# A change to a kernel

A Trainium2 kernel in Tile. Each change is traced through the code before it is run; then its result is given, and at the end why.

## The inputs

From the reference program:

~~~python
D_MODEL = 1024
BATCH = 1
SEQ = 1024
DEPTH = 1
N_META = 16
BLOCK = 128
LEAD_PAD = BLOCK - N_META
SB_HEAD_DIM = 64
SB_WIDTH = D_MODEL // 2
SB_HEADS = SB_WIDTH // SB_HEAD_DIM
HG_HEAD_DIM = 128
HG_WIDTH = D_MODEL - SB_WIDTH
HG_HEADS = HG_WIDTH // HG_HEAD_DIM
MIX_WIDTH = SB_WIDTH + HG_WIDTH
IN_SPLITS = [SB_WIDTH, SB_WIDTH, SB_WIDTH, HG_WIDTH, HG_WIDTH, HG_WIDTH, HG_WIDTH]
IN_PROJ_WIDTH = sum(IN_SPLITS)
N_GROUPS = 4
EXPERTS_PER_GROUP = 8
N_EXPERTS = N_GROUPS * EXPERTS_PER_GROUP
TOP_K_IN_GROUP = 2
EXPERT_FF = D_MODEL // 2
MOE_BLOCK = 128
EPS = 1e-6
kernel_name = 'hymba_stickbreak_hgrn2_hier_moe'
_drawn_inputs = setup_inputs
def setup_inputs(seed: int = 0) -> dict:
    key = jax.random.key(seed)
    ks = jax.random.split(key, 18)
    f32 = jnp.float32
    def nrm(k, shape, scale):
        return jax.random.normal(k, shape, f32) * scale
    return {
        'x': nrm(ks[0], (BATCH, SEQ, D_MODEL), 1.0),
        'meta_tokens': nrm(ks[1], (N_META, D_MODEL), 1.0),
        'lb_logits': nrm(ks[2], (DEPTH + 1, HG_WIDTH), 0.1).at[-1].add(2.0),
        'g_mix': 1.0 + nrm(ks[3], (DEPTH, D_MODEL), 0.02),
        'w_in': nrm(ks[4], (DEPTH, D_MODEL, IN_PROJ_WIDTH), D_MODEL ** -0.5),
        'sb_gain': 1.0 + nrm(ks[5], (DEPTH, SB_WIDTH), 0.02),
        'hg_gain': 1.0 + nrm(ks[6], (DEPTH, HG_WIDTH), 0.02),
        'w_out': nrm(ks[7], (DEPTH, MIX_WIDTH, D_MODEL), MIX_WIDTH ** -0.5),
        'g_ffn': 1.0 + nrm(ks[8], (DEPTH, D_MODEL), 0.02),
        'w_router_group': nrm(ks[9], (DEPTH, D_MODEL, N_GROUPS), D_MODEL ** -0.5),
        'b_router_group': nrm(ks[10], (DEPTH, N_GROUPS), 0.01),
        'w_router_expert': nrm(ks[11], (DEPTH, D_MODEL, N_EXPERTS), D_MODEL ** -0.5),
        'b_router_expert': nrm(ks[12], (DEPTH, N_EXPERTS), 0.01),
        'w_expert_gate': nrm(ks[13], (DEPTH, N_EXPERTS, D_MODEL, EXPERT_FF), D_MODEL ** -0.5),
        'w_expert_up': nrm(ks[14], (DEPTH, N_EXPERTS, D_MODEL, EXPERT_FF), D_MODEL ** -0.5),
        'w_expert_down': nrm(ks[15], (DEPTH, N_EXPERTS, EXPERT_FF, D_MODEL), EXPERT_FF ** -0.5),
        'g_final': 1.0 + nrm(ks[16], (D_MODEL,), 0.02),
    }
def setup_inputs(seed=0):
    import zlib
    import numpy as np
    out = dict(_drawn_inputs(seed))
    spreads = {}
    factors = {'hg_gain': 2.984,
     'b_router_group': 12.435,
     'b_router_expert': 13.881,
     'g_final': 8.188,
     'sb_gain': 3.586,
     'g_ffn': 2.886}
    for name, (base, spread) in spreads.items():
        noise = np.random.default_rng([zlib.crc32(name.encode()), seed]).standard_normal(out[name].shape)
        drawn = base * np.exp(spread * noise) if base else spread * noise
        out[name] = __import__('jax').numpy.asarray(drawn.astype(out[name].dtype))
    for name, factor in factors.items():
        out[name] = (out[name] * factor).astype(out[name].dtype)
    return out
~~~

## The kernel

This version passes the check below. Parts that the changes do not touch are left out, as marked.

~~~python
from contextlib import ExitStack
import concourse.bass as bass
import concourse.tile as tile
from concourse import mybir
from concourse._compat import with_exitstack
F32 = mybir.dt.float32
F32R = mybir.dt.float32r
BF16 = mybir.dt.bfloat16
I32 = mybir.dt.int32
U32 = mybir.dt.uint32
AF = mybir.ActivationFunctionType
ALU = mybir.AluOpType
AX = mybir.AxisListType
PSUM = bass.MemoryType.PSUM
DRAM = bass.MemoryType.DRAM
P = 128
T = 1024
M = 16
W = M + T
NT = T // P
D = 1024
KD = D // P
EPS = 1e-6
def bcast(ap, n):
    return bass.AP(tensor=ap.tensor, offset=ap.offset, ap=[[0, P], [1, n]])
@with_exitstack
def kernel_body(
# ... lines 28 to 43 left out
    w_expert_up: bass.AP,
    w_expert_down: bass.AP,
    g_final: bass.AP,
    out: bass.AP,
):
    nc = tc.nc
# ... lines 50 to 52 left out
    def pool(name, bufs, side="left", **kw):
        return tc.tile_pool(name=name, bufs=bufs, side=side, reuse_waits="tile", **kw)
    const = ctx.enter_context(pool("const", 1))
    dram = ctx.enter_context(tc.tile_pool(name="dram", bufs=1, space=DRAM))
    psum = ctx.enter_context(tc.tile_pool(name="psum", bufs=2, space=PSUM))
    def after(first, then):
        tc.add_manual_dep(then.ins, first.ins.name, mybir.DependencyInfo(mybir.DependencyClass.Sync, mybir.DependencyReason.DATA), reason="pace")
    def bank(tag):
        return psum.tile([P, 512], F32, name=tag, tag=tag)
    def bank4(tag):
        return bank(tag).rearrange("p (a b) -> p a b", b=P)
    ones = const.tile([P, P], F32, name="ones")
    nc.vector.memset(ones, 1.0)
    ident = const.tile([P, P], F32, name="ident")
    nc.gpsimd.affine_select(ident, ones, pattern=[[1, P]], compare_op=ALU.is_equal, fill=0.0,
                            base=0, channel_multiplier=-1)
    small = const.tile([P, 18], F32, name="small")
    nc.vector.memset(small[:, 0:1], 0.0)
    nc.vector.memset(small[:, 1:17], -0.5)
    zero, mhalf = small[:, 0:1], small[:, 1:17]
    nc.scalar.activation(small[:, 17:18], zero, AF.Sigmoid)
    def mixed_rows(i, n):
        return mixed[i // 4].rearrange("(u p) d -> p u d", p=P)[:, i % 4:i % 4 + n, :]
    def rstd_of(pl, ss, n, count, tag, eng=nc.vector, **kw):
        np_ = ss.shape[0]
        v = pl.tile([P, 2, n], F32, name=tag, tag=tag, **kw)
        eng.tensor_scalar(v[:np_, 0, :], ss, 1.0 / count, EPS, op0=ALU.mult, op1=ALU.add)
        nc.gpsimd.tensor_tensor(v[:np_, 1, :], v[:np_, 0, :], mhalf[:np_, :n], op=ALU.pow)
        return v[:, 1, :]
    NE, NG, EG, C = 32, 4, 8, 104
    rt = ctx.enter_context(pool("rt", 1))
    iota = rt.tile([P, P], F32, name="iota")
    nc.gpsimd.iota(iota, pattern=[[1, P]], base=0, channel_multiplier=0, allow_small_or_imprecise_dtypes=True)
    tokb = rt.tile([P, NT], F32, name="tokb")
    nc.gpsimd.iota(tokb, pattern=[[P, NT]], base=-T, channel_multiplier=1, allow_small_or_imprecise_dtypes=True)
    eid = rt.tile([P, NT, 2], F32, name="eid")
    rank = rt.tile([P, NT, 2], F32, name="rank")
    gate = rt.tile([P, NT, 2], F32, name="gate")
    tab = rt.tile([P, 2, NE], F32, name="tab")
    idx = rt.tile([P, NE], I32, name="idx")
    cnt = rt.tile([P, NE], F32, name="cnt")
    mixed = [dram.tile([4 * P, D], F32, name=f"mixed{i}") for i in range(2)]
    mrows = dram.tile([T, D], F32, name="mrows")
    a_ctx, m_ctx, h_ctx, w_ctx = ExitStack(), ExitStack(), ExitStack(), ExitStack()
    apool = a_ctx.enter_context(pool("apool", 1, side="right"))
    aH = apool.tile([P, KD, W], F32R, name="aH")
    aL = apool.tile([P, KD, W], F32R, name="aL")
    mc = m_ctx.enter_context(pool("mc", 1))
    FULL = [(0, 346), (346, 348), (694, 346)]
    START = [(0, 272), (272, 384), (656, 384)]
    REAL = [(M, 512), (M + 512, 512)]
# ... lines 104 to 107 left out
    gm = att.tile([P, NT + 1, 4, 64], F32, name="gm", tag="av", bufs=1).rearrange("p a b c -> p (a b c)")[:, :D]
    def load_rows(i):
        n = M if i < 0 else P
        xt = att.tile([P, W], F32, name="xt", tag=("beta1", "keep")[i % 2], bufs=2)[:n, :D]
        nc.sync.dma_start(xt, meta_tokens if i < 0 else x2[P * i:P * i + P])
        return xt
    def norm_rows(i, xt):
        n = M if i < 0 else P
        c0 = 0 if i < 0 else M + P * i
        ss = att.tile([P, 1], F32, name="xss")[:n]
        xn = att.tile([P, W], F32, name="xn", tag=("kh", "kl")[i % 2])[:n, :D]
# ... lines 119 to 129 left out
    def merge(*streams, until=None):
        live = list(streams)
        while live:
            st = min(live, key=lambda q: q[0])
            try:
                ns = next(st[1])
                st[0] = max(q[0] for q in live) + 1e-3 if ns is None else st[0] + ns / st[2]
            except StopIteration:
                live.remove(st)
                if st is until:
                    return
# ... lines 141 to 144 left out
    def load_block():
        col = next(blocks, None)
        if col is not None:
            at = (att, dict(tag="qs")) if raws else (wp, dict(bufs=1))
            raws.append((col, at[0].tile([P, KD, P], F32, name="wraw", **at[1])))
            nc.sync.dma_start(raws[-1][1], w_in_k[:, :, col:col + P])
    def split_block(eng=nc.vector):
        if raws:
            col, raw = raws.pop(0)
            hi = wp.tile([P, KD, P], F32R, name="whi")
            nc.scalar.activation(hi, raw, AF.Copy)
            lo = wp.tile([P, KD, P], F32R, name="wlo")
            eng.tensor_tensor(lo, raw, hi.bitcast(F32), op=ALU.subtract)
            halves.append((col, hi, lo))
    def project_chunk(hi, lo, c0, n, evac, at=None):
        ps = bank("pj")
        for k in range(KD):
            nc.tensor.matmul(ps[:, :n], lhsT=hi[:, k], rhs=aH[:, k, c0:c0 + n], start=k == 0, stop=False)
            nc.tensor.matmul(ps[:, :n], lhsT=hi[:, k], rhs=aL[:, k, c0:c0 + n], start=False, stop=False)
            nc.tensor.matmul(ps[:, :n], lhsT=lo[:, k], rhs=aH[:, k, c0:c0 + n], start=False, stop=k == KD - 1)
            if k == KD // 2 - 1:
                if at is not None:
                    at()
                yield 12 * 0.42 * n
        evac(c0, n, ps[:, :n])
        yield 12 * 0.42 * n
    def project(col, chunks, evac):
        got, hi, lo = halves.pop(0)
        assert got == col
        load_block()
        for ci, (c0, n) in enumerate(chunks):
            yield from project_chunk(hi, lo, c0, n, evac, split_block if ci == 1 else None)
# ... lines 177 to 191 left out
    wmeta = mc.tile([P, 2 * P], F32R, name="wmeta")
    nc.gpsimd.memset(wmeta.bitcast(F32), 0.0)
    sbg = mc.tile([P, 512], F32, name="sbg")
    hgg = mc.tile([P, 512], F32, name="hgg")
    def pair_tiles():
        QS = [att.tile([P, T], F32R, name=f"qs{h}", tag="qs") for h in range(2)]
        KH = [att.tile([P, W], F32R, name=f"kh{h}", tag="kh") for h in range(2)]
        KL = [att.tile([P, W], F32R, name=f"kl{h}", tag="kl") for h in range(2)]
        V = att.tile([P, NT + 1, 4, 64], F32R, name="av", bufs=1)
        return QS, KH, KL, V
    def pair_project(pr, QS, KH, KL, V, between):
        vs = stg.tile([P, NT + 1, P], F32, name="stg").rearrange("p a b -> p (a b)")
        def ev_v(c0, n, ps):
            nc.scalar.activation(vs[:, c0:c0 + n], ps, AF.Copy)
        def ev_k(c0, n, ps):
            for h in range(2):
                a, b = slice(64 * h, 64 * h + 64), slice(64 - 64 * h, 128 - 64 * h)
                c = slice(c0, c0 + n)
                nc.scalar.activation(KH[h][a, c], ps[a], AF.Copy)
                nc.vector.tensor_sub(KL[h][a, c], ps[a], KH[h][a, c].bitcast(F32))
                nc.scalar.activation(KH[h][b, c], ps[a], AF.Copy)
                nc.vector.tensor_copy(KL[h][b, c], KL[h][a, c].bitcast(F32))
        def ev_q(c0, n, ps):
            c = slice(c0 - M, c0 - M + n)
            for h in range(2):
                a, b = slice(64 * h, 64 * h + 64), slice(64 - 64 * h, 128 - 64 * h)
                nc.scalar.activation(QS[h][a, c], ps[a], AF.Copy)
                nc.vector.tensor_sub(QS[h][b, c], ps[a], QS[h][a, c].bitcast(F32))
# ... lines 220 to 242 left out
    def pair_attend(pr, QS, KH, KL, V, stored=None):
        beta = {}
        def weights(i, h):
            S = M + P * (i + 1)
            nch = -(-S // 512)
            cut = [(c * S // nch) // 2 * 2 for c in range(nch)] + [S]
            bt = beta[i, h] = att.tile([P, W - P * (1 - i % 2)], F32, name=f"beta{i % 2}", bufs=2)
            keep = att.tile([P, W + 1], F32, name="keep", bufs=2)
# ... lines 251 to 268 left out
        def turn_meta(p, h):
            pt = bank4("tr")
            for u in range(2):
                nc.tensor.transpose(pt[:M, u, :], beta[2 * p + u, h][:, 0:M], ident)
            t = wmeta.rearrange("p (u t) -> p u t", u=2)
            hi, lo = t[64 * h:64 * h + M], t[64 * h + 32:64 * h + 32 + M]
            nc.scalar.activation(hi, pt[:M, 0:2], AF.Copy)
            nc.vector.tensor_sub(lo, pt[:M, 0:2], hi.bitcast(F32))
        def turn(p, h, g):
            pt = bank4("tr")
            n = 3 if g == p else 4
            for q, (s, u) in enumerate(((0, 0), (0, 1), (1, 1)) if g == p else ((0, 0), (0, 1), (1, 0), (1, 1))):
                c = M + P * (2 * g + s)
                nc.tensor.transpose(pt[:, q, :], beta[2 * p + u, h][:, c:c + P], ident)
            hi = att.tile([P, 4, P], F32R, name="wH", bufs=2)
            lo = att.tile([P, 4, P], F32R, name="wL", bufs=2)
            nc.scalar.activation(hi[:, :n], pt[:, :n], AF.Copy)
            nc.vector.tensor_sub(lo[:, :n], pt[:, :n], hi[:, :n].bitcast(F32))
            return hi, lo
        def finish(o4, i0, G):
            o8 = o4[:, :G, :].rearrange("p b (h d) -> p (b h) d", d=64)
            y = att.tile([P, 2 * G, 64], F32, name="oy", bufs=1)
            nc.scalar.activation(y, o8, AF.Square)
            ss = att.tile([P, 8], F32, name="oss")
# ... lines 293 to 301 left out
        def mix(p, h, o, g, hi, lo):
            for t in (hi, lo):
                for s in range(2):
                    c, w = (slice(0, 2 * P), slice(2 * s, 2 * s + 2)) if s == 0 or g < p else (slice(P, 2 * P), slice(2, 3))
                    nc.tensor.matmul(o[:, c], lhsT=V[:, 2 * g + s + 1, 2 * h:2 * h + 2], rhs=t[:, w],
                                     start=g == 0 and s == 0 and t is hi, stop=False)
        pending, turning = iter(()), []
        units = [(p, h) for p in range(NT // 2) for h in range(2)]
        def turn_out(p, oT):
            nonlocal pending
            o4 = bank4("o")
            for u in range(2):
                nc.tensor.transpose(o4[:, u, :], oT[:, P * u:P * u + P], ident)
            pending = finish(o4, 2 * p, 2)
            next(pending)
# ... lines 317 to 319 left out
        for n, (p, h) in enumerate(units):
# ... lines 321 to 343 left out
            if h == 0:
                oT = att.tile([P, 2 * P], F32, name="oT", bufs=1)
# ... lines 346 to 360 left out
    lbt = mc.tile([8, P], F32, name="lbt")
# ... lines 362 to 364 left out
    lbs = mc.tile([P, 4, 4], F32, name="lbs")
# ... lines 366 to 371 left out
    scT = hgp.tile([P, NT, P], F32, name="scT")
    def make_masks(last):
        for B in (1, 2, 4, 8, 16):
            n = 64 // B
            m = mc.tile([P, n, B], F32, name=f"mask{B}")
# ... lines 377 to 381 left out
            if B in (4, 16):
                low = mc.tile([P, n, B], F32, name=f"low{B}")
# ... lines 384 to 387 left out
    def head_tiles():
        Q2 = hgp.tile([P, NT, 192], F32, name="Q2", tag="Q2")
        F = hgp.tile([P, W], F32, name="F", tag="F")
        kR = hgp.tile([P, W], F32, name="kR")
        V = hgp.tile([P, NT + 1, P], F32, name="hv")
        return Q2, F, kR, V
    def head_project(hd, Q2, F, kR, V):
        st = stg.tile([P, NT + 1, P], F32, name="stg").rearrange("p a b -> p (a b)")
        def ev_f(c0, n, ps):
            c = slice(c0, c0 + n)
            nc.scalar.activation(F[:, c], ps, AF.Sigmoid)
            nc.scalar.activation(kR[:, c], ps, AF.Sigmoid, scale=-1.0)
            nc.gpsimd.tensor_scalar(F[:, c], F[:, c], lbc[:, hd:hd + 1], lb[:, hd:hd + 1], op0=ALU.mult, op1=ALU.add)
            nc.gpsimd.tensor_scalar(kR[:, c], kR[:, c], lbc[:, hd:hd + 1], 1.0, op0=ALU.mult, op1=ALU.mult)
        def ev_i(c0, n, ps):
            nc.scalar.activation(st[:, c0:c0 + n], ps, AF.Copy)
        def ev_q(c0, n, ps):
            s = hgp.tile([P, 520], F32, name="hsg", tag="hsg", bufs=2)[:, :512]
            nc.scalar.activation(s, ps, AF.Sigmoid)
            c = (c0 - M) // P
            nc.vector.tensor_tensor(Q2[:, c:c + 4, 0:P], ps.rearrange("p (c t) -> p c t", t=P),
                                    s.rearrange("p (c t) -> p c t", t=P), op=ALU.mult)
# ... lines 410 to 448 left out
    def head_gate(hd, G):
        def ev_g(c0, n, ps):
            s = hgp.tile([P, 520], F32, name="hsg", tag="hsg", bufs=2)[:, :512]
            nc.scalar.activation(s, ps, AF.Sigmoid)
            nc.vector.tensor_tensor(s, ps, s, op=ALU.mult)
            c = (c0 - M) // P
            pt = bank4("tr")
            for u in range(4):
                nc.tensor.transpose(pt[:, u, :], s[:, P * u:P * u + P], ident)
            nc.vector.tensor_tensor(G[:, c:c + 4, :], pt, hgg[:, None, P * hd:P * hd + P].to_broadcast([P, 4, P]), op=ALU.mult)
        yield from project(3072 + P * hd, REAL, ev_g)
    def head_scores(qC, Q2, F, kR):
# ... lines 461 to 463 left out
        for B in (1, 2, 4, 8, 16, 32, 64):
# ... lines 465 to 476 left out
            elif B in (2, 8):
                z3 = hgp.tile([P, 3, T // 2], F32, name="Z3", tag="Q2")
# ... lines 479 to 513 left out
            Tn = hgp.tile([P, na], F32, name=f"T{2 * B}", **(dict(tag="hsg", bufs=2) if B == 1 else {}))
# ... lines 515 to 522 left out
    def head_out(hd, qC, Tb, kR, V, g_tile):
        KT = stg.tile([P, NT + 1, P], F32, name="stg")
# ... lines 525 to 527 left out
        Y = hgp.tile([P, NT, P], F32, name="hY", tag="Q2")
        for g in range(2):
            U = bank4("tr")
# ... lines 531 to 536 left out
            for u in range(4):
                c = 4 * g + u
                S2 = hgp.tile([P, P], F32, name="S", bufs=2)
# ... lines 540 to 543 left out
                S = S2
# ... lines 545 to 549 left out
            ss = hgp.tile([P, 4], F32, name="hss", bufs=2)
# ... lines 551 to 561 left out
    for u in range(4):
# ... lines 563 to 569 left out
        Q2, F, kR, V = head
        qC = hgp.tile([P, T], F32, name="qC")
        rest, g_tile = [], []
        def gate_block():
            g_tile.append(hgp.tile([P, NT, P], F32, name="hG", tag="F"))
            yield from head_gate(u, g_tile[0])
        def head_mix():
            Tb = yield from head_scores(qC, Q2, F, kR)
            rest.append(head_out(u, qC, Tb, kR, V, g_tile))
            if u < 3:
                yield from rest[0]
# ... lines 581 to 591 left out
    NA, NB_ = 10, 8
    ringB = ctx.enter_context(pool("ringB", NB_, side="right"))
    wop = o_ctx.enter_context(pool("wop", 2, side="right"))
    FIRST, THEN = (0, 1, 4, 5), (2, 3, 6, 7)
    wo = {q: [ringB.tile([P, 2, D], F32R, name=f"wo{q}{u}", tag="w") for u in range(2)] for q in (0, 2, 1)}
    def split_out(ks, tag):
        raw = {}
        for n, k in enumerate(ks + (None,)):
            if k is not None:
                raw[k] = wop.tile([P, D], F32, name="wraw", **tag)
# ... lines 602 to 609 left out
    def router_weights():
        nc.sync.dma_start(gff, bcast(g_ffn, D))
        nc.gpsimd.memset(wr, 0.0)
        nc.sync.dma_start(wr[:, :, :NG], w_router_group[0].rearrange("(k p) n -> p k n", p=P))
        nc.sync.dma_start(wr[:, :, 8:], w_router_expert[0].rearrange("(k p) n -> p k n", p=P))
        nc.sync.dma_start(rbias[:, :NG], bcast(b_router_group, NG))
        nc.sync.dma_start(rbias[:, 8:], bcast(b_router_expert, NE))
        nc.sync.dma_start(grow, g_ffn.rearrange("o (k p) -> (o k) p", p=P))
        gp = bank("tr")
        nc.tensor.transpose(gp[:, :KD], grow, ident[:KD, :KD])
        nc.scalar.activation(gcol[:, :, 0], gp[:, :KD], AF.Copy)
        nc.gpsimd.tensor_tensor(wr, wr, gcol.to_broadcast([P, KD, 8 + NE]), op=ALU.mult)
    def load_mixed(i, k0):
        mx_t = wop.tile([P, 2, 2 * P], F32, name="mxt")
        nc.sync.dma_start(mx_t, mixed_rows(i, 1)[:, 0].rearrange("p (a c) -> p a c", a=2)[:, :, P * k0:P * k0 + 2 * P])
        return mx_t
    def load_sum(i, src):
        ht = wop.tile([P, D], F32, name="ht")
        nc.sync.dma_start(ht, src[P * i:P * i + P])
        return ht
    def turn_mixed(mx_t):
        mH = wop.tile([P, 4, P], F32R, name="mH")
        mL = wop.tile([P, 4, P], F32R, name="mL")
        pt = bank4("tr")
        for k in range(4):
            nc.tensor.transpose(pt[:, k, :], mx_t[:, k // 2, k % 2 * P:k % 2 * P + P], ident)
        nc.scalar.activation(mH, pt, AF.Copy)
        nc.vector.tensor_sub(mL, pt, mH.bitcast(F32))
        return mH, mL
    def half(h, ks, mH, mL, ht):
        hps = bank("pj")
        c = slice(512 * h, 512 * h + 512)
        for k, j in enumerate(ks):
            hi, lo = (w[:, j % 2, c] for w in wo[j // 2])
            nc.tensor.matmul(hps, lhsT=mH[:, k], rhs=hi, start=k == 0, stop=False)
            nc.tensor.matmul(hps, lhsT=mH[:, k], rhs=lo, start=False, stop=False)
            nc.tensor.matmul(hps, lhsT=mL[:, k], rhs=hi, start=False, stop=k == 3)
        nc.vector.tensor_add(ht[:, c], hps, ht[:, c])
        return 2600
    rings = [None, ringB]
    def piece(shape, n):
        return rings[0 if 2 <= n % (NA + NB_) < 2 + NA else 1].tile(shape, F32, name="w", tag="w")
    FLY = [1]
    flying = []
    def paced(t, src):
        flying.append(nc.sync.dma_start(t, src))
        if len(flying) > FLY[0]:
            after(flying[-1 - FLY[0]], flying[-1])
    def load_piece(sel, part, n):
        if part < 4:
            j, w = part // 2, (w_expert_gate, w_expert_up)[part % 2]
            t = piece([P, 4, 512], n)
            paced(t, w[0, sel].rearrange("o (p k) n -> p (o k) n", p=P)[:, 4 * j:4 * j + 4, :])
        else:
            j = part - 4
            t = piece([P, 2, D], n)
            paced(t, w_expert_down[0, sel].rearrange("o (p k) n -> p (o k) n", p=P)[:, 2 * j:2 * j + 2, :])
        return t
    pieces = []
    def load_until(n):
        while len(pieces) < min(n, 6 * NE):
            e, part = divmod(len(pieces), 6)
            pieces.append(load_piece(slice(e, e + 1), part, len(pieces)))
    def route(i, rp, r):
        V = nc.vector
        lg = wk.tile([P, 8 + NE], F32, name="lg", bufs=1)
        V.scalar_tensor_tensor(lg, rp[:, :8 + NE], r, rbias, op0=ALU.mult, op1=ALU.add)
        gl8, le = lg[:, :8], lg[:, 8:].rearrange("p (g e) -> p g e", g=NG)
        gm8 = wk.tile([P, 8], F32, name="gm8")
        V.max(gm8, gl8)
        gi = wk.tile([P, 8], U32, name="gi")
        V.max_index(gi, gm8, gl8)
        out_of = wk.tile([P, NG], F32, name="outof", bufs=1)
        V.tensor_tensor(out_of, iota[:, :NG], gi[:, 0:1].to_broadcast([P, NG]), op=ALU.not_equal)
        V.scalar_tensor_tensor(le, out_of[:, :, None].to_broadcast([P, NG, EG]), -3.0e38, le, op0=ALU.mult, op1=ALU.add)
        e8 = wk.tile([P, 8], F32, name="e8")
        V.max(e8, lg[:, 8:])
        ei = wk.tile([P, 8], U32, name="ei")
        V.max_index(ei, e8, lg[:, 8:])
        A = wk.tile([P, 2, NE], F32, name="A", bufs=1)
        V.tensor_tensor(A, iota[:, None, :NE].to_broadcast([P, 2, NE]), ei[:, 0:2, None].to_broadcast([P, 2, NE]), op=ALU.is_equal)
        As = wk.tile([P, NE], F32R, name="As", bufs=1)
        V.tensor_add(As, A[:, 0, :], A[:, 1, :])
        return A, As, (gl8, gm8, e8, ei)
    def gates(i, A, gl8, gm8, e8, ei):
        V = nc.vector
        d = wk.tile([P, NG], F32, name="gd", bufs=1)
        V.tensor_scalar(d, gl8[:, :NG], gm8[:, 0:1], None, op0=ALU.subtract)
        dv = wk.tile([P, 2], F32, name="dv")
        V.tensor_sub(dv[:, 0:1], e8[:, 0:1], e8[:, 1:2])
        V.tensor_sub(dv[:, 1:2], e8[:, 1:2], e8[:, 0:1])
        sp = wk.tile([P, NG], F32, name="gsp", bufs=1)
        sn = wk.tile([P, NG], F32, name="gsn", bufs=1)
        nc.scalar.activation(sp, d, AF.Sigmoid)
        nc.scalar.activation(sn, d, AF.Sigmoid, scale=-1.0)
        nc.scalar.activation(dv, dv, AF.Sigmoid)
        V.tensor_copy(eid[:, i, :], ei[:, 0:2])
        V.reciprocal(sn, sn)
        pg = wk.tile([P, 2], F32, name="pg")
        V.tensor_tensor(sp, sp, sn, op=ALU.mult)
        V.tensor_reduce(pg[:, 0:1], sp, axis=AX.X, op=ALU.add)
        V.reciprocal(pg[:, 1:2], pg[:, 0:1])
        V.tensor_scalar(gate[:, i, :], dv, pg[:, 1:2], None, op0=ALU.mult)
        gv = wk.tile([P, 2, NE], F32, name="gv", bufs=1)
        V.tensor_tensor(gv, A, gate[:, i, :, None].to_broadcast([P, 2, NE]), op=ALU.mult)
        return gv
    def place(i, A, As, at):
        V = nc.vector
        rp = bank("tr")
        nc.tensor.matmul(rp[:, :NE], lhsT=ones, rhs=asum, start=True, stop=False)
        nc.tensor.matmul(rp[:, :NE], lhsT=tri, rhs=As, start=False, stop=True)
        tv = wk.tile([P, 2, NE], F32R, name="tv", bufs=1)
        V.tensor_scalar(tv, A, tokb[:, i:i + 1], None, op0=ALU.mult)
        jk = wk.tile([P, 2, NE], F32, name="rj", bufs=1)
        V.tensor_tensor(jk, A, rp[:, None, :NE].to_broadcast([P, 2, NE]), op=ALU.mult)
        V.tensor_reduce(rank[:, i, :], jk, axis=AX.X, op=ALU.add)
        ohs = wk.tile([P, 2, C], F32R, name="soh", bufs=1)
        V.tensor_tensor(ohs, iota[:, None, :C].to_broadcast([P, 2, C]), rank[:, i, :, None].to_broadcast([P, 2, C]), op=ALU.is_equal)
# ... lines 728 to 732 left out
        for j in range(2):
            nc.tensor.matmul(tp[:C, :NE], lhsT=ohs[:, j], rhs=tv[:, j], start=j == 0, stop=j == 1)
        if i == 0:
            V.tensor_copy(tab[:C, 0, :], tp[:C, :NE])
        elif i < NT - 1:
            V.tensor_add(tab[:C, 0, :], tab[:C, 0, :], tp[:C, :NE])
        else:
            V.scalar_tensor_tensor(idx[:C], tp[:C, :NE], float(T), tab[:C, 0, :], op0=ALU.add, op1=ALU.add)
            gv = gates(i, A, *at)
            V.tensor_add(asum, asum, As.bitcast(F32))
        gp = bank("tr")
        for j in range(2):
            nc.tensor.matmul(gp[:C, :NE], lhsT=ohs[:, j].bitcast(F32), rhs=gv[:, j], start=j == 0, stop=j == 1)
        if i == 0:
            V.tensor_copy(tab[:C, 1, :], gp[:C, :NE])
        else:
            V.tensor_add(tab[:C, 1, :], tab[:C, 1, :], gp[:C, :NE])
        yield 430
    NF = 4
    ready = []
    def out_project():
        units = [(i, 0) for i in range(NF, NT)] + [(i, j) for i in range(NF) for j in range(2)] + [(i, 1) for i in range(NF, NT)]
        def norm(i, ht, mt, ss):
            if i < NT - 1:
                nc.gpsimd.dma_start(out2[P * i:P * i + P], ht)
            v = wk.tile([P, 2], F32, name="rm")
# ... lines 759 to 761 left out
            nc.vector.scalar_tensor_tensor(mt, ht.rearrange("t (p k) -> t k p", k=KD), r, gff.rearrange("t (p k) -> t k p", k=KD),
                                           op0=ALU.mult, op1=ALU.mult)
            nc.gpsimd.dma_start(mrows[P * i:P * i + P, :], mt.rearrange("t k p -> t (k p)"))
            if i == NT - 1:
                nc.gpsimd.dma_start(out2[P * i:P * i + P], ht)
            return r
        def turn_h(ht, hT, h):
            pt = bank4("tr")
            for k in range(4):
                nc.tensor.transpose(pt[:, k, :], ht[:, (4 * h + k) * P:(4 * h + k + 1) * P], ident)
            nc.scalar.activation(hT[:, 4 * h:4 * h + 4, :], pt, AF.Copy)
        def logits(rp, hT, h):
            for k in range(4 * h, 4 * h + 4):
                nc.tensor.matmul(rp[:, :8 + NE], lhsT=hT[:, k, :], rhs=wr[:, k, :], start=k == 0, stop=k == KD - 1)
        def sums_of(u):
            i, j = units[u]
            return load_sum(i, x2 if j == 0 else out2) if j == 0 or i >= NF else ht
# ... lines 779 to 782 left out
        for u, (i, j) in enumerate(units):
# ... lines 784 to 793 left out
            if j == 1:
                mt = wk.tile([P, KD, P], F32, name="mt", bufs=2)
                ss = wk.tile([P, 2], F32, name="ss2")
                sq = mt.rearrange("t k p -> t (k p)")
                nc.scalar.activation(sq[:, :512], ht[:, :512], AF.Square, scale=D ** -0.5, accum_out=ss[:, 0:1])
            if was:
                hT = wop.tile([P, KD, P], F32, name="mT", bufs=1)
# ... lines 801 to 813 left out
            else:
                hT = wop.tile([P, KD, P], F32, name="mT", bufs=1)
# ... lines 816 to 836 left out
        cps = bank("tr")
        nc.tensor.matmul(cps[:, :NE], lhsT=ones, rhs=asum, start=True, stop=True)
        nc.vector.tensor_copy(cnt, cps[:, :NE])
    def all_sums():
        for ns in split_out(FIRST, dict(tag="ht", bufs=2)):
# ... lines 842 to 849 left out
        router_weights()
        ready.append(True)
        yield from sums
    side = [last[0], all_sums(), 45000]
    hout = [last[0], rest[0], 42000]
    merge(last, side, hout, until=hout)
    h_ctx.close()
    wk = o_ctx.enter_context(pool("wk", 2, side="right"))
    wo[3] = [wk.tile([P, 2, D], F32R, name=f"wo3{u}", bufs=1) for u in range(2)]
    gff = wk.tile([P, D], F32, name="gff", bufs=1)
    wr = wk.tile([P, KD, 8 + NE], F32, name="wr", bufs=1)
    rbias = wk.tile([P, 8 + NE], F32, name="rbias", bufs=1)
    nc.vector.memset(rbias, -3.0e38)
    gcol = wk.tile([P, KD, 1], F32, name="gcol", bufs=1)
    grow = wk.tile([KD, P], F32, name="grow", bufs=1)
    tri = wk.tile([P, P], F32R, name="tri", bufs=1)
    nc.gpsimd.affine_select(tri, ones, pattern=[[1, P]], compare_op=ALU.is_gt, fill=0.0, base=0, channel_multiplier=-1)
    asum = wk.tile([P, NE], F32, name="asum", bufs=1)
    nc.vector.memset(asum, 0.0)
# ... lines 869 to 874 left out
    o_ctx.close()
    ex = ctx.enter_context(pool("ex", 1))
    NX = 2
    xgs = [ex.tile([P, D], F32, name=f"xg{u}") for u in range(NX)]
    for t in xgs:
        nc.scalar.activation(t, zero.to_broadcast([P, D]), AF.Copy)
    spl = ctx.enter_context(pool("spl", 3))
    def gather(dst, src, ix):
        nc.gpsimd.indirect_dma_start(out=dst, out_offset=None, in_=src,
                                     in_offset=bass.IndirectOffsetOnAxis(ap=ix, axis=0),
                                     bounds_check=T - 1, oob_is_err=False)
    def expert_tokens(xg):
        for h in range(2):
            pt = bank4("tr")
            for k in range(4):
                nc.tensor.transpose(pt[:, k, :C], xg[:C, (4 * h + k) * P:(4 * h + k + 1) * P], ident[:C, :C])
            yield h, pt[:, :, :C]
    def gather_in(e):
        gather(xgs[e % NX][:C], mrows[:, :], idx[:C, e:e + 1])
    def expert_in(e):
        mH, mL = [], []
        for h, pt in expert_tokens(xgs[e % NX]):
            mH.append(ex.tile([P, 4, C], F32R, name=f"emH{h}", bufs=2))
            mL.append(ex.tile([P, 4, C], F32R, name=f"emL{h}", bufs=2))
            nc.scalar.activation(mH[h], pt, AF.Copy)
            nc.vector.tensor_sub(mL[h], pt, mH[h].bitcast(F32))
        if e + NX < NE:
            gather_in(e + NX)
        return mH, mL
    def split(w):
        wh = spl.tile([P, 2, 512], F32R, name="wh")
        wl = spl.tile([P, 2, 512], F32R, name="wl")
        nc.scalar.activation(wh, w, AF.Copy)
        nc.vector.tensor_sub(wl, w, wh.bitcast(F32))
        return wh, wl
    def hidden(gps, ups, **kw):
        hb = ex.tile([P, 4, P], F32, name="hb", **kw)[:C]
        nc.scalar.activation(hb, gps.rearrange("t (p k) -> t k p", k=4), AF.Silu)
        nc.vector.tensor_tensor(hb, ups.rearrange("t (p k) -> t k p", k=4), hb, op=ALU.mult)
        return hb
    def turn_hidden(hb):
        pt = bank4("tr")
        for k in range(4):
            nc.tensor.transpose(pt[:, k, :C], hb[:, k, :], ident[:C, :C])
        return pt[:, :, :C]
    def add_rows(y, ix):
        nc.gpsimd.indirect_dma_start(out=out2, out_offset=bass.IndirectOffsetOnAxis(ap=ix, axis=0), in_=y, in_offset=None,
                                     bounds_check=T - 1, oob_is_err=False, compute_op=ALU.add)
    def three(ps, aH, aL, wh, wl, k, last):
        for u in range(2):
            hi, lo = (t[(k + u) // 4][:, (k + u) % 4] for t in (aH, aL))
            nc.tensor.matmul(ps, lhsT=hi, rhs=wh[:, u], start=k + u == 0, stop=False)
            nc.tensor.matmul(ps, lhsT=hi, rhs=wl[:, u], start=False, stop=False)
            nc.tensor.matmul(ps, lhsT=lo, rhs=wh[:, u], start=False, stop=k + u == last)
    steps = []
    for e in range(NE + 1):
        at = (2, 3, 4, 5) if e < NE - 1 else (1, 1, 2, 2)
        for c in range(8):
            if e < NE:
                steps.append((True, e, c))
            if e > 0:
                steps += [(False, e - 1, d) for d in range(4) if at[d] == c]
    AHEAD = 2
    halves = []
    for e in range(NX):
        gather_in(e)
    mHL = [expert_in(0)]
    live = {}
    def run_steps(upto):
        for n in range(live.get("n", 0), min(upto + AHEAD, len(steps) + AHEAD)):
            live["n"] = n + 1
            if n < len(steps):
                first, e, c = steps[n]
                if first:
                    w = pieces[6 * e + 2 * (c // 4) + c % 2][:, 2 * (c // 2 % 2):2 * (c // 2 % 2) + 2, :]
                else:
                    w = pieces[6 * e + 4 + c % 2][:, :, 512 * (c // 2):512 * (c // 2) + 512]
                halves.append(split(w))
            if n >= AHEAD:
                step(*steps[n - AHEAD], *halves.pop(0))
    def step(first, e, c, wh, wl):
        if first:
            if c == 0:
                live["g"], live["u"] = bank("pj")[:C], bank("z")[:C]
                load_until(min(6 * e + NA + NB_, 6 * NE))
            if c == 4 and e + 1 < NE:
                mHL.append(expert_in(e + 1))
            three(live["gu"[c % 2]], *mHL[e], wh, wl, 2 * (c // 2), KD - 1)
            if c == 7:
                live["hb"] = hidden(live["g"], live["u"])
            if (c == 1 - (e == NE - 1) and 0 < e) or (c == 7 and e == NE - 1):
                pt = turn_hidden(live["hb"])
                hH = live["hH"] = ex.tile([P, 4, C], F32R, name="hH")
                hL = live["hL"] = ex.tile([P, 4, C], F32R, name="hL")
                nc.scalar.activation(hH, pt, AF.Copy)
                nc.vector.tensor_sub(hL, pt, hH.bitcast(F32))
        else:
            if c == 0:
                live["y"] = ex.tile([P, D], F32, name="y", bufs=2)[:C]
            if c % 2 == 0:
                live["yps"] = bank("o")[:C]
            three(live["yps"], [live["hH"]], [live["hL"]], wh, wl, 2 * (c % 2), 3)
            if c % 2 == 1:
                h = slice(256 * (c - 1), 256 * (c - 1) + 512)
                nc.scalar.activation(live["y"][:, h], live["yps"], AF.Copy, scale=tab[:C, 1, e:e + 1])
            if c == 3 and e < NE - 1:
                add_rows(live["y"], idx[:C, e:e + 1])
    run_steps(12)
    most = rt.tile([P, 1], F32, name="most")
    nc.vector.tensor_reduce(most, cnt, axis=AX.X, op=ALU.max)
    mosti = rt.tile([P, 1], I32, name="mosti")
    nc.vector.tensor_copy(mosti, most)
    biggest = nc.values_load(mosti[0:1, 0:1], min_val=0, max_val=T)
    run_steps(steps.index((True, NE - 1, 0)))
    NR = -(-T // C) - 1
    NB = NR * NE
    with tc.If(biggest > C):
        bb = ex.tile([P, 2, NR, NE], F32, name="bb", tag="emL0", bufs=2)
        nc.gpsimd.iota(bb[:, 0], pattern=[[C, NR], [0, NE]], base=C, channel_multiplier=0, allow_small_or_imprecise_dtypes=True)
        nc.gpsimd.iota(bb[:, 1], pattern=[[0, NR], [1, NE]], base=0, channel_multiplier=0, allow_small_or_imprecise_dtypes=True)
        flags = xgs[(NE - 1) % NX].bitcast(I32)[:, :2 * NR * NE].rearrange("p (a r e) -> p a r e", a=2, r=NR)
        nc.vector.tensor_tensor(flags[:, 0], cnt[:, None, :].to_broadcast([P, NR, NE]), bb[:, 0], op=ALU.is_gt)
        nc.vector.tensor_copy(flags[:, 1], bb[:, 1])
        bf = bb.rearrange("p a r e -> p a (r e)")
        fl = flags.rearrange("p a r e -> p a (r e)")
        flying.clear()
        with tc.For_i(0, NB, 1) as b:
            wanted = nc.values_load(fl[0:1, 0, bass.ds(b, 1)], min_val=0, max_val=1)
            with tc.If(wanted > 0):
                ev = nc.values_load(fl[0:1, 1, bass.ds(b, 1)], min_val=0, max_val=NE - 1,
                                    engines=[mybir.EngineType.SP])
                cur = ex.tile([P, 2], F32, name="cur")
                nc.vector.tensor_copy(cur, bf[:, :, bass.ds(b, 1)].rearrange("p a b -> p (a b)"))
                mine = ex.tile([P, 2, NT * 2], F32, name="mine")
                nc.vector.tensor_scalar(mine[:, 0], eid.rearrange("p i j -> p (i j)"), cur[:, 1:2], None, op0=ALU.is_equal)
                nc.vector.tensor_scalar(mine[:, 1], rank.rearrange("p i j -> p (i j)"), cur[:, 0:1], None, op0=ALU.subtract)
                tp = bank("pj")
                for q in range(2 * NT):
                    i, j = divmod(q, 2)
                    oh = ex.tile([P, C], F32, name="boh", bufs=2)
                    nc.vector.tensor_scalar(oh, iota[:, :C], mine[:, 1, q:q + 1], mine[:, 0, q:q + 1], op0=ALU.is_equal, op1=ALU.mult)
                    mv = ex.tile([P, 2], F32, name="bmv", bufs=2)
                    nc.vector.tensor_copy(mv[:, 0:1], tokb[:, i:i + 1])
                    nc.vector.tensor_copy(mv[:, 1:2], gate[:, i, j:j + 1])
                    nc.tensor.matmul(tp[:C, 0:2], lhsT=oh, rhs=mv, start=q == 0, stop=q == 2 * NT - 1)
                bt = ex.tile([P, 2], F32, name="bt")
                nc.vector.tensor_copy(bt[:C], tp[:C, :2])
                bi = ex.tile([P, 1], I32, name="bi")
                nc.vector.tensor_scalar(bi[:C], bt[:C, 0:1], float(T), None, op0=ALU.add)
                ws = [load_piece(bass.ds(ev, 1), part, 6 * NE + part) for part in range(6)]
                mT = [ex.tile([P, 4, C], F32, name=f"emT{h}", tag=f"emH{h}", bufs=2) for h in range(2)]
                gather(xgs[NE % NX][:C], mrows[:, :], bi[:C, 0:1])
                for h, pt in expert_tokens(xgs[NE % NX]):
                    nc.scalar.activation(mT[h], pt, AF.Copy)
                gps, ups = bank("pj")[:C], bank("z")[:C]
                for k in range(KD):
                    for q, ps in ((0, gps), (1, ups)):
                        nc.tensor.matmul(ps, lhsT=mT[k // 4][:, k % 4], rhs=ws[2 * (k // 4) + q][:, k % 4, :], start=k == 0, stop=k == KD - 1)
                hT = ex.tile([P, 4, C], F32, name="hT", tag="hH")
                nc.scalar.activation(hT, turn_hidden(hidden(gps, ups, tag="y", bufs=2)), AF.Copy)
                y = ex.tile([P, D], F32, name="y", bufs=2)[:C]
                for h in range(2):
                    c = slice(512 * h, 512 * h + 512)
                    yps = bank("o")[:C]
                    for k in range(4):
                        nc.tensor.matmul(yps, lhsT=hT[:, k, :], rhs=ws[4 + k // 2][:, k % 2, c], start=k == 0, stop=k == 3)
                    nc.scalar.activation(y[:, c], yps, AF.Copy, scale=bt[:C, 1:2])
                add_rows(y, bi[:C, 0:1])
    run_steps(len(steps))
    z = piece([P, 2, D], 6 * NE + 6)
    own = idx[:C, NE - 1:NE]
    nc.gpsimd.memset(z[:, 0], 0.0)
    gather(z[:C, 0], out2, own)
    gfi = piece([P, D], 6 * NE + 7)
    nc.sync.dma_start(gfi, bcast(g_final, D))
    def last_norm(z, n):
        ss = ex.tile([P, 1], F32, name="fss", bufs=4)[:n]
        nc.scalar.activation(z[:n, 1], z[:n, 0], AF.Square, accum_out=ss)
        r = rstd_of(ex, ss, 1, D, "rf", nc.gpsimd, bufs=4)
        nc.vector.scalar_tensor_tensor(z[:n, 0], z[:n, 0], r[:n], gfi[:n], op0=ALU.mult, op1=ALU.mult)
    zs = []
    for i in range(NT):
# ... lines 1057 to 1061 left out
    nc.vector.tensor_add(z[:C, 0], z[:C, 0], live["y"])
    last_norm(z, C)
    nc.gpsimd.indirect_dma_start(out=out2, out_offset=bass.IndirectOffsetOnAxis(ap=own, axis=0), in_=z[:C, 0], in_offset=None,
                                 bounds_check=T - 1, oob_is_err=False)
_INS = ['x', 'meta_tokens', 'lb_logits', 'g_mix', 'w_in', 'sb_gain', 'hg_gain', 'w_out', 'g_ffn',
        'w_router_group', 'b_router_group', 'w_router_expert', 'b_router_expert',
        'w_expert_gate', 'w_expert_up', 'w_expert_down', 'g_final']
_OUTS = [((1, 1024, 1024), 'float32')]
def kernel(**inputs):
# ... lines 1071 to 1077 left out
    for name in _INS:
        a = _np.ascontiguousarray(inputs[name])
        arrays[f"in_{name}_dram"] = a
        args.append(nc.dram_tensor(f"in_{name}_dram", a.shape, _mybir.dt.from_np(a.dtype), kind="ExternalInput").ap())
    for i, (shape, dtype) in enumerate(_OUTS):
        dt = _mybir.dt.from_np(_np.dtype(dtype))
        args.append(nc.dram_tensor(f"out_{i}_dram", shape, dt, kind="ExternalOutput").ap())
# ... lines 1085 to 1090 left out
~~~

## The check

Each version is built for the chip and then run in the instruction-level simulator with its race detector on. The run must end, and the outputs must be finite and agree with the reference within bounds. A version can fail by a data race, a semaphore race, a deadlock, NaN or inf, wrong values, a read of memory that it has not written, or a refusal by the build. The simulator fills memory that was never written with NaN and refuses most reads of bytes that still belong to an earlier tile. Tile gives a tile its slot at its first write; tiles of one tag take their slots in the order in which the code first writes them, while other ready work may be reordered; a deadlock over slots is found when the kernel is built.

## Change 1, to the kernel above

~~~diff
--- before.py
+++ after.py
@@ -79,7 +79,7 @@
         eng.tensor_scalar(v[:np_, 0, :], ss, 1.0 / count, EPS, op0=ALU.mult, op1=ALU.add)
         nc.gpsimd.tensor_tensor(v[:np_, 1, :], v[:np_, 0, :], mhalf[:np_, :n], op=ALU.pow)
         return v[:, 1, :]
-    NE, NG, EG, C = 32, 4, 8, 104
+    NE, NG, EG, C = 32, 4, 8, 96
     rt = ctx.enter_context(pool("rt", 1))
     iota = rt.tile([P, P], F32, name="iota")
     nc.gpsimd.iota(iota, pattern=[[1, P]], base=0, channel_multiplier=0, allow_small_or_imprecise_dtypes=True)
@@ -724,7 +724,7 @@
         V.tensor_tensor(jk, A, rp[:, None, :NE].to_broadcast([P, 2, NE]), op=ALU.mult)
         V.tensor_reduce(rank[:, i, :], jk, axis=AX.X, op=ALU.add)
         ohs = wk.tile([P, 2, C], F32R, name="soh", bufs=1)
-        V.tensor_tensor(ohs, iota[:, None, :C].to_broadcast([P, 2, C]), rank[:, i, :, None].to_broadcast([P, 2, C]), op=ALU.is_equal)
+        V.tensor_tensor(ohs, slot[:, None, :].to_broadcast([P, 2, C]), rank[:, i, :, None].to_broadcast([P, 2, C]), op=ALU.is_equal)
         if i < NT - 1:
             gv = gates(i, A, *at)
             V.tensor_add(asum, asum, As.bitcast(F32))
@@ -864,6 +864,15 @@
     grow = wk.tile([KD, P], F32, name="grow", bufs=1)
     tri = wk.tile([P, P], F32R, name="tri", bufs=1)
     nc.gpsimd.affine_select(tri, ones, pattern=[[1, P]], compare_op=ALU.is_gt, fill=0.0, base=0, channel_multiplier=-1)
+    slot = wk.tile([P, C], F32, name="slot", bufs=1)
+    near = slot[:, :64].rearrange("p (e d c b) -> p e c d b", e=2, d=4, c=2)
+    for e in range(2):
+        for c in range(2):
+            nc.gpsimd.iota(near[:, e, c], pattern=[[2, 4], [16 if e == c else 8, 4]], base=c if e == c else 64 + c, channel_multiplier=0,
+                           allow_small_or_imprecise_dtypes=True)
+    nc.gpsimd.iota(slot[:, 64:].rearrange("p (d b) -> p d b", b=4), pattern=[[1, 8], [16, 4]], base=8, channel_multiplier=0,
+                   allow_small_or_imprecise_dtypes=True)
+    nc.vector.tensor_scalar(idx[C:], ones[C:, :NE], float(T), None, op0=ALU.mult)
     asum = wk.tile([P, NE], F32, name="asum", bufs=1)
     nc.vector.memset(asum, 0.0)
     merge(last, side, until=last)
@@ -890,7 +899,7 @@
                 nc.tensor.transpose(pt[:, k, :C], xg[:C, (4 * h + k) * P:(4 * h + k + 1) * P], ident[:C, :C])
             yield h, pt[:, :, :C]
     def gather_in(e):
-        gather(xgs[e % NX][:C], mrows[:, :], idx[:C, e:e + 1])
+        gather(xgs[e % NX], mrows[:, :], idx[:, e:e + 1])
     def expert_in(e):
         mH, mL = [], []
         for h, pt in expert_tokens(xgs[e % NX]):
@@ -970,15 +979,15 @@
                 nc.vector.tensor_sub(hL, pt, hH.bitcast(F32))
         else:
             if c == 0:
-                live["y"] = ex.tile([P, D], F32, name="y", bufs=2)[:C]
+                live["y"] = ex.tile([P, D], F32, name="y", bufs=2)
             if c % 2 == 0:
                 live["yps"] = bank("o")[:C]
             three(live["yps"], [live["hH"]], [live["hL"]], wh, wl, 2 * (c % 2), 3)
             if c % 2 == 1:
                 h = slice(256 * (c - 1), 256 * (c - 1) + 512)
-                nc.scalar.activation(live["y"][:, h], live["yps"], AF.Copy, scale=tab[:C, 1, e:e + 1])
+                nc.scalar.activation(live["y"][:C, h], live["yps"], AF.Copy, scale=tab[:C, 1, e:e + 1])
             if c == 3 and e < NE - 1:
-                add_rows(live["y"], idx[:C, e:e + 1])
+                add_rows(live["y"], idx[:, e:e + 1])
     run_steps(12)
     most = rt.tile([P, 1], F32, name="most")
     nc.vector.tensor_reduce(most, cnt, axis=AX.X, op=ALU.max)
@@ -989,13 +998,13 @@
     NR = -(-T // C) - 1
     NB = NR * NE
     with tc.If(biggest > C):
-        bb = ex.tile([P, 2, NR, NE], F32, name="bb", tag="emL0", bufs=2)
-        nc.gpsimd.iota(bb[:, 0], pattern=[[C, NR], [0, NE]], base=C, channel_multiplier=0, allow_small_or_imprecise_dtypes=True)
-        nc.gpsimd.iota(bb[:, 1], pattern=[[0, NR], [1, NE]], base=0, channel_multiplier=0, allow_small_or_imprecise_dtypes=True)
+        bb = [ex.tile([P, NR, NE], F32, name=f"bb{u}", tag=f"emL{u}", bufs=2) for u in range(2)]
+        nc.gpsimd.iota(bb[0], pattern=[[C, NR], [0, NE]], base=C, channel_multiplier=0, allow_small_or_imprecise_dtypes=True)
+        nc.gpsimd.iota(bb[1], pattern=[[0, NR], [1, NE]], base=0, channel_multiplier=0, allow_small_or_imprecise_dtypes=True)
         flags = xgs[(NE - 1) % NX].bitcast(I32)[:, :2 * NR * NE].rearrange("p (a r e) -> p a r e", a=2, r=NR)
-        nc.vector.tensor_tensor(flags[:, 0], cnt[:, None, :].to_broadcast([P, NR, NE]), bb[:, 0], op=ALU.is_gt)
-        nc.vector.tensor_copy(flags[:, 1], bb[:, 1])
-        bf = bb.rearrange("p a r e -> p a (r e)")
+        nc.vector.tensor_tensor(flags[:, 0], cnt[:, None, :].to_broadcast([P, NR, NE]), bb[0], op=ALU.is_gt)
+        nc.vector.tensor_copy(flags[:, 1], bb[1])
+        bf = [t.rearrange("p r e -> p (r e)") for t in bb]
         fl = flags.rearrange("p a r e -> p a (r e)")
         flying.clear()
         with tc.For_i(0, NB, 1) as b:
@@ -1004,7 +1013,8 @@
                 ev = nc.values_load(fl[0:1, 1, bass.ds(b, 1)], min_val=0, max_val=NE - 1,
                                     engines=[mybir.EngineType.SP])
                 cur = ex.tile([P, 2], F32, name="cur")
-                nc.vector.tensor_copy(cur, bf[:, :, bass.ds(b, 1)].rearrange("p a b -> p (a b)"))
+                for u in range(2):
+                    nc.vector.tensor_copy(cur[:, u:u + 1], bf[u][:, bass.ds(b, 1)])
                 mine = ex.tile([P, 2, NT * 2], F32, name="mine")
                 nc.vector.tensor_scalar(mine[:, 0], eid.rearrange("p i j -> p (i j)"), cur[:, 1:2], None, op0=ALU.is_equal)
                 nc.vector.tensor_scalar(mine[:, 1], rank.rearrange("p i j -> p (i j)"), cur[:, 0:1], None, op0=ALU.subtract)
@@ -1059,7 +1069,7 @@
     for i in range(NT):
         last_norm(zs[i], P)
         nc.sync.dma_start(out2[P * i:P * i + P], zs[i][:, 0])
-    nc.vector.tensor_add(z[:C, 0], z[:C, 0], live["y"])
+    nc.vector.tensor_add(z[:C, 0], z[:C, 0], live["y"][:C])
     last_norm(z, C)
     nc.gpsimd.indirect_dma_start(out=out2, out_offset=bass.IndirectOffsetOnAxis(ap=own, axis=0), in_=z[:C, 0], in_offset=None,
                                  bounds_check=T - 1, oob_is_err=False)
~~~

### Trace

**Step 1. The hunks.**
- H1: `C` goes from 104 to 96. It sizes `ohs`, `emH*`, `emL*`, `hH`, `hL`, the `[:C]` PSUM slices and `NR`.
- H2: `ohs` compares `rank` with `slot`, not with `iota[:, :C]`.
- H3: new `wk` tile `slot` [128, 96] fp32, five GpSimd iotas into it, and a VectorE write of `idx[96:128]`.
- H4: `gather_in` covers all 128 partitions of `xgs` and `idx`.
- H5: `live["y"]` is the whole [128, 1024] tile. The activation writes `[:C]`. `add_rows` takes all 128 rows.
- H6: `bb` becomes two tiles, tags `emL0` and `emL1`.
- H7: `cur` is filled by two copies.
- H8: the last add reads `live["y"][:C]`.

**Step 2. Is `slot` a permutation of 0..95?** In `near`, column = 32e + 8d + 4c + b.
- e=0, c=0: base 0, value 2d + 16b, columns 8d+b. Values {0,2,4,6} + {0,16,32,48}.
- e=0, c=1: base 65, value 65 + 2d + 8b, columns 8d+4+b. d=0: 65,73,81,89; d=3: 71,79,87,95. All odd numbers 65..95.
- e=1, c=0: base 64, value 64 + 2d + 8b, columns 32+8d+b. All even numbers 64..94.
- e=1, c=1: base 1, value 1 + 2d + 16b. Values {1,3,5,7} + {0,16,32,48}.
- Columns 64..95: value 8 + d + 16b, d<8, b<4. Values 8..15, 24..31, 40..47, 56..63.

The first and fourth give 0..7, 16..23, 32..39, 48..55; with the fifth that is 0..63. The second and third give 64..95. That is 4×16 + 32 = 96 distinct values over 96 distinct columns. `channel_multiplier=0` makes every partition equal. Each column has one writer, and each iota is a GpSimd write to SBUF with dim 0 as partitions.

**Step 3. H2, consistency of the permutation.** `ohs[t, j, s]` is 1 where `slot[s] == rank[t, j]`. Both `tp[:C, :NE]` (token ids) and `gp[:C, :NE]` (gates) use the same `ohs` as `lhsT`, so row s of `idx` and row s of `tab[:, 1]` describe the same token. Rank 0 lands on row 0, rank 65 on row 4, rank 63 on row 64+4·7+3 = 95. An empty row sums to 0, plus `float(T)`, gives 1024. A rank of 96 or more matches no column and goes to the `If` block, which tests `rank - cur[0]` against `iota[:, :C]`. The two sets stay disjoint. Both VectorE inputs start at partition 0. `slot` is traced beside `tri`, before `merge(last, side, until=last)`, where `place` has the other `wk` tiles available; the lines of `out_project` that call `place` are left out.

**Step 4. `idx[C:]`.** `tensor_scalar(idx[C:], ones[C:, :NE], float(T), None, op0=mult)` writes 1024 on partitions 96..127, start at quadrant 3, input and output alike. The fp32 to int32 write is exact at 1024. `place` writes `idx[:C]` at i = 7. Rows 0..95 and 96..127 are disjoint, and together every row of `idx[:, e:e+1]` has a writer. The VectorE neighbour after it is `memset(asum)`, one operand, no two-input hazard.

**Step 5. H4, the gather.** `bounds_check=T - 1` is 1023, `oob_is_err=False`, so index 1024 rows are skipped. The destination `xgs` is zeroed over [128, 1024] by `activation(t, zero.to_broadcast([P, D]), AF.Copy)`. `expert_tokens` reads only `xg[:C]`. For e = 31, `xgs[1]` is later reused as `flags`, after `expert_in(31)` is traced at step (True, 30, 4). Nothing unwritten is read here.

**Step 6. H5, who writes `live["y"][96:128]`?** The steps for expert 0: `at = (2,3,4,5)` in round e=1, so (False,0,0..3) follow (True,1,2..5).
- c=0: `ex.tile([P, D], name="y", bufs=2)`, a new tile; `yps = bank("o")[:96]`.
- c=1: h = 0:512, activation writes `y[:96, 0:512]`.
- c=3: h = 512:1024, activation writes `y[:96, 512:1024]`; then `add_rows(live["y"], idx[:, 0:1])`.

`add_rows` passes `in_=y` with `in_offset=None`: the source is a direct pattern of 128 partitions × 4096 bytes. The offset and the bounds check sit on the destination, `out_offset=IndirectOffsetOnAxis(ap=ix)`. No printed line writes partitions 96..127 of any `y` tile: there is no memset, and `hidden(..., tag="y")` in the `If` block writes `[:C]` only. Pool `ex` opens after `o_ctx.close()`, so for e = 0 and 1 those bytes either were never written or belong to a tile of a closed pool. For e = 2 onward the slot rotates, and the rows are still not this tile's.

Are the rows with index 1024 read at all? Their writes are dropped, so no value of them reaches `out2`. Whether the source row of an out-of-range index is fetched, the Trainium skill does not say. What the printed operand shows is a source pattern over rows 96..127, 32 × 4096 bytes that this tile never wrote. Step (False,0,3) has index 8 + 9 = 17 in `steps`, so it runs in the second `run_steps`, on every schedule.

If the bytes are still owned by an earlier tile, the read of the full pattern is refused. If the skipped rows are never read, nothing shows. `ex` follows phases that filled SBUF heavily (`aH`, `aL` alone are 2 × 33,280 bytes per partition), so stale ownership is the likelier state; the exact addresses cannot be formed.

**Step 7. H6 and H7.** `NR = ceil(1024/96) - 1 = 10`, `NB = 320`. One `bb` tile is 10×32×4 = 1280 bytes; an `emL` tile is 4×96×4 = 1536 bytes, so the tag size holds. Slots: when the `If` opens, `expert_in(31)` holds one slot of each `emL` tag, and expert 30's slot is released after (True,30,7). Each `bb[u]` takes the free one. The loop body allocates `emH` tags, not `emL`, so no slot cycle arises. `flags` spans 640 of 1024 int32 columns. Blocks start at 96, 192, ..., 960, reaching rank 1055. `cur[:, 0]` takes the block start and `cur[:, 1]` the expert, as `mine` expects. With 2048 assignments over 32 experts the mean is 64; the scaled router biases make a count above 96 plausible, and the block handles it. Tag `y` inside the loop: expert 30's `y` is allocated after the `If`, so both slots can free.

**Step 8. H8 and duplicates.** For e = 31 no `add_rows` runs; `z[:C, 0] + live["y"][:C]` reads only written rows, and `own` stays `idx[:C]`. The Trainium skill, "DMA: Bandwidth & Descriptors", requires unique destination indices within one scatter; the in-range indices of one expert are distinct tokens, and the repeated 1024 is skipped. Shapes: 128 source rows against 128 indices agree.

**Step 9. Forecast.** The permutation, the index fill, the gather and the overflow path close. One fault is open: `add_rows(live["y"], idx[:, e:e + 1])` names source partitions 96..127 that no instruction writes under that tile. It is met first at expert 0's scatter, on every schedule, before any output comparison. The expected failure is a refused read of unwritten or stale bytes. A pass remains possible if rows with index 1024 are never read and the check goes row by row.

Verdict before the run: it reads memory that it has not written, or goes out of bounds (chance of passing: 42 in 100).

### Result

The version read memory that it had not written, or went out of bounds.

~~~text
RuntimeError: Attempt to read data for sbuf tensor y_7996 (id: 990) accessed memory that's potentially conflicting with
  - hv_4168 (line 392, id: 440)
  - wr_6043 (line 860, id: 647)
  - rbias_6044 (line 861, id: 648)
  - gcol_6046 (line 863, id: 649)
  - tri_6048 (line 865, id: 651)
  - slot_6050 (line 867, 
~~~

## Trying a fix

Step 6 found it: `y_7996` (id 990), read by `add_rows`, still conflicts with `hv_4168`, `wr_6043`, `slot_6050` and others; the message is cut after these. Each `y` must own rows 96..127 before its scatter; filling them keeps the 128-row scatter, which slicing to `[:C]` would undo.

~~~diff
--- before.py
+++ after.py
@@ -981,4 +981,5 @@
             if c == 0:
                 live["y"] = ex.tile([P, D], F32, name="y", bufs=2)
+                nc.vector.memset(live["y"][C:], 0.0)
             if c % 2 == 0:
                 live["yps"] = bank("o")[:C]
~~~

The memset gives every `live["y"]` tile rows 96..127, and the two activations give rows 0..95, so the scatter reads only its own bytes. No space is added. The slot is now claimed at c = 0 rather than c = 1, still in tag order and after expert e - 2's scatter. Index 1024 drops the zero rows. What remains is a fault hidden later, in the 128-row gather, the overflow block or the values; none is visible. Chance of passing: 88 in 100.

The patched version passed the check.

The pass confirms that the patched version reads only written bytes of `y` and that its values agree; it was not run on a chip. The memset cures the fault, adds no order beyond the tile's own, and keeps the 128-row scatter. It costs a VectorE write for each expert, also for expert 31, whose `y` is not scattered. Two lasting tiles zeroed once, as `xgs` are, would be another place.

## Why change 1 failed

The deciding rule is the check's: most reads of bytes that still belong to an earlier tile are refused. With `in_=y, in_offset=None` the source pattern takes in all 128 partitions, and the rule was applied to it although `idx[C:]` holds 1024, past `bounds_check=T - 1`. Before the change, `y` was sliced `[:C]` and `add_rows` took `idx[:C, e:e + 1]`, so only written rows were read.

On a chip (not run) the stale rows would do no harm if out-of-range rows are dropped.

The trace in hindsight. Step 6 decided it, and it holds.

The result settles two doubts of step 6. The bytes were stale, owned by tiles of closed pools, not fresh NaN. The simulator refuses the source pattern even where the index is 1024, which removes the pass that step 9 left possible.

Step 3 placed `slot` before the calls of `place` on left-out lines. Step 5 assumed that rows with index 1024 are skipped, and step 7 took counts above 96 as plausible. The trace named no second fault, and the patched version showed none.

To carry over. When an indirect scatter's source is widened from `[:C]` to all partitions, check that each added row is written under that same tile before the DMA, even where its index lies past `bounds_check`. A tile allocated anew on each trip needs that write each time.
